# A change to a kernel

A Trainium2 kernel in Tile for eight cores. Each change is traced through the code before it is run; then its result is given, and at the end why.

## The inputs

From the reference program:

~~~python
D_MODEL = 1024
BATCH = 1
SEQ = 1024
DEPTH = 1
HGRN_EXPAND = 128
HGRN_HEADS = D_MODEL // HGRN_EXPAND
HGRN_DK = HGRN_EXPAND
HGRN_DV = D_MODEL // HGRN_HEADS
HGRN_K_WIDTH = HGRN_HEADS * HGRN_DK
HGRN_V_WIDTH = HGRN_HEADS * HGRN_DV
CHUNK = 64
CONV_CH = D_MODEL
CONV_K = 31
D_FF = 2816
FFN_RESIDUAL = 0.5
N_MOD = 9
EPS = 1e-6
IN_SIZES = (HGRN_K_WIDTH, HGRN_K_WIDTH, HGRN_V_WIDTH, HGRN_V_WIDTH, 2 * CONV_CH, D_MODEL, D_MODEL)
IN_WIDTH = sum(IN_SIZES)
IN_SPLITS = tuple(int(s) for s in np.cumsum(IN_SIZES)[:-1])
kernel_name = "hybrid_hgrn2_conformer_macaron_adaln"
_drawn_inputs = setup_float32
def setup_float32(seed: int = 0) -> dict:
    key = jax.random.key(0)
    ks = jax.random.split(key, 24)
    D, L = D_MODEL, DEPTH
    nrm = lambda k, shape, fan_in: jax.random.normal(k, shape, jnp.float32) * (fan_in ** -0.5)
    gain = lambda k, shape: 1.0 + 0.02 * jax.random.normal(k, shape, jnp.float32)
    small = lambda k, shape: 0.02 * jax.random.normal(k, shape, jnp.float32)
    return {
        "x": jax.random.normal(ks[0], (BATCH, SEQ, D), jnp.float32),
        "c": jax.random.normal(ks[1], (BATCH, D), jnp.float32),
        "ada_w": nrm(ks[2], (L, D, N_MOD * D), D),
        "ada_b": small(ks[3], (L, N_MOD * D)),
        "norm_ffn1": gain(ks[4], (L, D)),
        "ffn1_w_in": nrm(ks[5], (L, D, 2 * D_FF), D),
        "ffn1_w_out": nrm(ks[6], (L, D_FF, D), D_FF),
        "norm_mix": gain(ks[7], (L, D)),
        "mix_w_in": nrm(ks[8], (L, D, IN_WIDTH), D),
        "hgrn_lb": 0.1 * jax.random.normal(ks[9], (L + 1, HGRN_K_WIDTH), jnp.float32),
        "hgrn_g": gain(ks[10], (L, HGRN_V_WIDTH)),
        "hgrn_w_o": nrm(ks[11], (L, HGRN_V_WIDTH, D), HGRN_V_WIDTH),
        "conv_w": nrm(ks[12], (L, CONV_K, CONV_CH), CONV_K),
        "conv_b": small(ks[13], (L, CONV_CH)),
        "conv_ln_g": gain(ks[14], (L, CONV_CH)),
        "conv_ln_b": small(ks[15], (L, CONV_CH)),
        "conv_w_o": nrm(ks[16], (L, CONV_CH, D), CONV_CH),
        "mix_w_out": nrm(ks[17], (L, D, D), D),
        "norm_ffn2": gain(ks[18], (L, D)),
        "ffn2_w_in": nrm(ks[19], (L, D, 2 * D_FF), D),
        "ffn2_w_out": nrm(ks[20], (L, D_FF, D), D_FF),
        "norm_final": gain(ks[21], (D,)),
    }
def setup_float32(seed=0):
    import zlib
    import numpy as np
    out = dict(_drawn_inputs(seed))
    spreads = {}
    factors = {'norm_ffn1': 6.824,
     'norm_mix': 7.402,
     'hgrn_lb': 8.0,
     'hgrn_g': 24.258,
     'conv_b': 64.0,
     'conv_ln_g': 64.0,
     'conv_ln_b': 64.0,
     'norm_ffn2': 25.134,
     'norm_final': 7.779}
    for name, (base, spread) in spreads.items():
        noise = np.random.default_rng([zlib.crc32(name.encode()), seed]).standard_normal(out[name].shape)
        drawn = base * np.exp(spread * noise) if base else spread * noise
        out[name] = __import__('jax').numpy.asarray(drawn.astype(out[name].dtype))
    for name, factor in factors.items():
        out[name] = (out[name] * factor).astype(out[name].dtype)
    return out
def setup_inputs():
    return {k: jnp.asarray(v).astype(jnp.bfloat16) for k, v in setup_float32(0).items()}
~~~

## The kernel

This version passes the check below. Parts that the changes do not touch are left out, as marked.

~~~python
from concourse import mybir
from concourse.masks import make_identity
from concourse.replica_groups import get_cc_xor_peer_info
ACT = mybir.ActivationFunctionType
ALU = mybir.AluOpType
BF = mybir.dt.bfloat16
F32 = mybir.dt.float32
GROUPS = [list(range(8))]
P = 128
EPS = 1e-6
LB_FLOOR = 4.5e-5
CORES = ("core_a", "core_b", "hbm")
RING = 18
NB2 = 7
H1_ORDER = (0, 2, 1, 3, 4, 6, 5, 7)
W2_EARLY = 2
def input_shard_spec():
    return {
        "x": (None, ("core_a", "core_b"), None),
        "c": (None, CORES),
        "ada_w": (None, CORES, None),
        "ffn1_w_out": (None, "hbm", None),
        "hgrn_lb": (None, CORES),
        "hgrn_g": (None, CORES),
        "conv_w": (None, None, CORES),
        "conv_b": (None, CORES),
    }
def kernel(tc, ins, outs):
    nc = tc.nc
    ET = mybir.EngineType
# ... lines 31 to 33 left out
    def after(i, dep):
        tc.add_manual_dep(i.ins, dep.ins.name, sync_dep, reason="keep the queue free for an exchange")
    def wdma(out, src, gate=None):
        i = sync.dma_start(out=out, in_=src)
        if gate is not None:
            after(i, gate)
        stream.append(i)
        if len(stream) > 3:
            tc.add_manual_dep(i.ins, stream[-4].ins.name, sync_dep, reason="bounded weight queue")
        return i
# ... lines 44 to 49 left out
    ):
        def mm(name="mm"):
            return pp.tile([P, 512], F32, name=name, tag="mm", bufs=4)
        def tp(name="tp"):
            return pp.tile([P, 8, P], BF, name=name, tag="tp", bufs=2)
        def slot(shape, name):
            t = rp.tile([P, 2048], BF, name=name, tag="w")
            v = t[:]
            if len(shape) == 2:
                return v.rearrange("p (a b) -> p a b", a=shape[0])
            return v.rearrange("p (a b c) -> p a b c", a=shape[0], b=shape[1])
        adaw = ins["ada_w"]
        crow = cp.tile([1, P], BF, name="crow")
        act.dma_start(out=crow[:], in_=ins["c"][:, :])
        a1 = wp.tile([P, 2048], BF, name="a1", tag="f4", bufs=8)
# ... lines 65 to 68 left out
        arow = cp.tile([80, P], BF, name="arow")
        xt = cp.tile([P, 2, 1024], BF, name="xt")
        sync.dma_start(out=xt[:, 0, :], in_=ins["x"][0, _ds(par * P, P), :])
        sync.dma_start(out=xt[:, 1, :], in_=ins["x"][0, _ds(P - par * P, P), :])
        epst = cp.tile([P, 1], F32, name="epst")
        dve.memset(epst[:], EPS)
        warm = cp.tile([P, 1], F32, name="warm")
        act.activation(warm[:], epst[:], ACT.Silu)
        mhalf = cp.tile([P, 1], F32, name="mhalf")
        dve.memset(mhalf[:], -0.5)
        ident = cp.tile([P, P], BF, name="ident")
        make_identity(nc, ident[:])
        pool.dma_start(out=arow[72:80, :], in_=ins["norm_ffn1"][0].rearrange("(k p) -> k p", p=P))
        pool.dma_start(out=arow[0:72, :], in_=ins["ada_b"][0].rearrange("(k p) -> k p", p=P))
        cs32 = cp.tile([P, 1], F32, name="cs32")
        cs = cp.tile([P, 2], BF, name="cs")
# ... lines 85 to 90 left out
        adab = cp.tile([P, 80], F32, name="adab")
        nf1 = adab[:, 72:80]
        modT = cp.tile([P, 72], F32, name="modT")
        modb = cp.tile([P, 72], BF, name="modb")
        def matvec(parts):
            ps = mm("modps")
            chunks = [v[:, i * P : (i + 1) * P] for v in parts for i in range(v.shape[-1] // P)]
            for i, v in enumerate(chunks):
                pe.matmul(ps[:, 2 * i : 2 * i + 2], lhsT=v, rhs=cs[:], start=True, stop=True)
            return ps
        def reduce_mod(ps, n, nm):
            mine = cp.tile([P, n], F32, name=nm + "mine")
            last = dve.tensor_reduce(out=mine[:], in_=ps[:, 0 : 2 * n].rearrange("p (n t) -> p n t", t=2), op=ALU.add, axis=mybir.AxisListType.X)
            return mine, last
        def share_mod(mine, n, nm):
            both = wp.tile([P, 9, n], F32, name=nm + "every", tag="b2", bufs=NB2)
            every = both[:, 0:8, :]
            with tc.collective(replica_groups=GROUPS, shared_outs=[every], sems=1) as cc:
                inc = cc.remote_dma_broadcast_einops(every, mine[:], remote_sem=cc.sems[0], repeat="R p f -> S p R f")
                cc.wait_inc(cc.sems[0], inc, acquire=[every])
            return both
        def add_mod(every, n, base):
            dve.tensor_reduce(out=modT[:, base : base + n], in_=every[:].rearrange("p r f -> p f r"), op=ALU.add, axis=mybir.AxisListType.X)
        def add_bias(every, n, base):
            dve.tensor_copy(every[:, 8, :], adab[:, base : base + n])
        def scale_of(j, g, nm):
            a = cp.tile([P, 8], F32, name=nm)
            dve.scalar_tensor_tensor(out=a[:], in0=modT[:, 8 * j : 8 * j + 8], scalar=1.0, in1=g, op0=ALU.add, op1=ALU.mult)
            return a
        def square_sum(xin, acc):
            junk = wp.tile([P, 1024], BF, name="junk", tag="b2", bufs=NB2)
            return act.activation(junk[:, 0 : xin.shape[-1]], xin, ACT.Square, scale=1.0 / 32, accum_out=acc)
        def split_cols(cols, n, nm):
            hi = cp.tile([P, n], BF, name=nm + "h")
            lo = cp.tile([P, n], BF, name=nm + "l")
            dve.tensor_copy(hi[:], cols)
            dve.tensor_sub(lo[:], cols, hi[:])
            return hi, lo
        def cast_cols(cols, n, nm):
            hi = cp.tile([P, n], BF, name=nm + "h")
            dve.tensor_copy(hi[:], cols)
            return (hi,)
        def spread(parts, n, nm):
            ps = mm(nm)
            for c in range(n):
                for t, v in enumerate(parts):
                    pe.matmul(ps[:, c * P : (c + 1) * P], lhsT=v[:, c : c + 1].to_broadcast([P, P]), rhs=ident[:], start=(t == 0), stop=(t == len(parts) - 1))
            return ps
        def warm_pe(n, lhsT, rhs):
            ps = mm("warm")
            for _ in range(n):
                pe.matmul(ps[:], lhsT=lhsT, rhs=rhs, start=True, stop=True)
        PIECES = ((0, 512), (512, 768), (768, 1024))
        def out_pieces(nm):
            return [mm(nm)[:, 0 : hi - lo] for lo, hi in PIECES]
        def residual_rms(x, ps, res, nm, copy, copy_at, ss_late=False, meanwhile=lambda: None):
            ss = cp.tile([P, 4], F32, name=nm + "ss")
            junk = wp.tile([P, 512], BF, name="junk2", tag="b2", bufs=NB2)
            for n, (a, b_) in enumerate(PIECES):
                dve.tensor_tensor(out=x[:, a:b_], in0=ps[n], in1=res[:, a:b_], op=ALU.add)
                if n < 2 - ss_late:
# ... lines 152 to 156 left out
            if ss_late:
                dve.tensor_scalar(out=ss[:, 2:3], in0=ss[:, 0:1], scalar1=EPS, scalar2=None, op0=ALU.add)
            lo = 512 if ss_late else 768
            dve.tensor_tensor_reduce(out=junk[:, 0 : 1024 - lo], in0=x[:, lo:1024], in1=x[:, lo:1024], scale=1.0 / 1024, scalar=ss[:, 2:3], op0=ALU.mult, op1=ALU.add, accum_out=ss[:, 3:4])
            meanwhile()
            rs = cp.tile([P, 1], F32, name=nm + "rs")
            pool.tensor_tensor(out=rs[:], in0=ss[:, 3:4], in1=mhalf[:], op=ALU.pow)
            for n, (a, b_) in enumerate(PIECES):
                if n != copy_at:
                    copy(a, b_)
            return rs[:]
        def norm_hT(x, ps, res, a, j_sh, outs_, nm, ss_late=False, meanwhile=lambda: None, idle=lambda: None):
            xb = wp.tile([P, 1024], BF, name="xb", tag="b2", bufs=NB2)
            rs = residual_rms(x, ps, res, "r" + nm, lambda lo, hi: act.activation(xb[:, lo:hi], x[:, lo:hi], ACT.Copy), -1, ss_late, meanwhile)
            idle()
            dg = cp.tile([P, P], BF, name="dg" + nm)
            dve.tensor_scalar(out=dg[:], in0=ident[:], scalar1=rs, scalar2=None, op0=ALU.mult)
            ts = [pp.tile([P, 2, P], F32, name="hT" + nm, tag=t, bufs=2) for t in ("tp", "hg", "tp", "hg")]
            for k in range(8):
                pe.matmul(ts[k // 2][:, k % 2, :], lhsT=xb[:, k * P : (k + 1) * P], rhs=dg[:], start=True, stop=True)
            for k in H1_ORDER:
                sh = modT[:, 8 * j_sh + k : 8 * j_sh + k + 1]
                t = ts[k // 2][:, k % 2]
                if k // 2 % 2:
                    act.activation(outs_(k), t, ACT.Identity, bias=sh, scale=a[:, k : k + 1])
                else:
                    dve.tensor_scalar(out=outs_(k), in0=t, scalar1=a[:, k : k + 1], scalar2=sh, op0=ALU.mult, op1=ALU.add)
        h1 = wp.tile([P, 8, 256], BF, name="h1", tag="f4", bufs=8)
        rsx = [cp.tile([P, 1], F32, name=f"rsx{i}") for i in range(2)]
        dg1 = [cp.tile([P, P], BF, name=f"dg1{i}") for i in range(2)]
        with tc.manual_schedule(engines={ET.PE, ET.DVE, ET.Activation}):
            m1_mine, m1_sent = reduce_mod(matvec([a1[:]]), 16, "m1")
            m1 = share_mod(m1_mine, 16, "m1")
            junk = wp.tile([P, 1024], BF, name="junk", tag="b2", bufs=NB2)
            rsp = cp.tile([P, 4], F32, name="rsp")
            def token_ss(i):
                xa, xb_ = xt[:, i, 0:512], xt[:, i, 512:1024]
                dve.tensor_tensor_reduce(out=junk[:, 0:512], in0=xa, in1=xa, scale=1.0 / 1024, scalar=EPS, op0=ALU.mult, op1=ALU.add, accum_out=rsp[:, 2 * i : 2 * i + 1])
                square_sum(xb_, rsp[:, 2 * i + 1 : 2 * i + 2])
                dve.tensor_add(rsx[i][:], rsp[:, 2 * i : 2 * i + 1], rsp[:, 2 * i + 1 : 2 * i + 2])
                return pool.tensor_tensor(out=rsx[i][:], in0=rsx[i][:], in1=mhalf[:], op=ALU.pow)
            token_ss(0)
            warm_pe(4, ident[:], a1[:, 0:512])
# ... lines 200 to 203 left out
            hts = [pp.tile([P, 2, 2, P], F32, name="hT1", tag=t, bufs=2) for t in ("tp", "hg", "tp", "hg")]
# ... lines 205 to 213 left out
            for k in range(8):
                sh, sc = modT[:, k : k + 1], A1[:, k : k + 1]
                t = hts[k // 2][:, k % 2].rearrange("p n t -> p (n t)")
                if k // 2 % 2:
                    act.activation(h1[:, k, :], t, ACT.Identity, bias=sh, scale=sc)
                else:
                    dve.tensor_scalar(out=h1[:, k, :], in0=t, scalar1=sc, scalar2=sh, op0=ALU.mult, op1=ALU.add)
        prow = cp.tile([35, P], BF, name="prow")
        prm = cp.tile([P, 35], F32, name="prm")
        wrow = cp.tile([31, P], BF, name="wrow")
        cbrow = cp.tile([1, P], BF, name="cbrow")
        wrow4 = cp.tile([31, 4, 4, 32], BF, name="wrow4")
        cbrow4 = cp.tile([1, 4, 4, 32], BF, name="cbrow4")
        gfin = cp.tile([P, 1024], BF, name="gfin")
        def late_params():
            for n, key in enumerate(("norm_mix", "norm_ffn2", "conv_ln_g", "conv_ln_b")):
                after(pool.dma_start(out=prow[8 * n : 8 + 8 * n, :], in_=ins[key][0].rearrange("(k p) -> k p", p=P)), rs_last)
            pool.dma_start(out=prow[32:33, :], in_=ins["hgrn_g"][:, :])
            pool.dma_start(out=prow[33:35, :], in_=ins["hgrn_lb"][:, :])
            pool.dma_start(out=wrow[:], in_=ins["conv_w"][0])
            pool.dma_start(out=cbrow[:], in_=ins["conv_b"][:, :])
        nmix, nf2, lng, lnb = (prm[:, 8 * n : 8 + 8 * n] for n in range(4))
        hg = prm[:, 32:33]
        ones = cp.tile([P, P], BF, name="ones")
        after(pool.memset(ones[:], 1.0 / 1024), rs_last)
        ones128 = cp.tile([P, P], BF, name="ones128")
        pool.memset(ones128[:], 1.0 / 128)
        cmask = cp.tile([P, P], BF, name="cmask")
# ... lines 242 to 244 left out
        smask = cp.tile([P, 8, P], F32, name="smask")
        pool.memset(smask[:], 1.0)
        pool.memset(smask[:, :, 0:1], 0.0)
        attS = cp.tile([P, 8, P], BF, name="attS")
        after(pool.memset(attS[:], 0.0), rs_last)
        ux = cp.tile([P, 4, 8 + 256], BF, name="ux")
        after(pool.memset(ux[:, :, 0:8], 0.0), rs_last)
        ux8 = cp.tile([P, 4, 256], BF, name="ux8")
        after(pool.memset(ux8[0:64], 1.0), rs_last)
        flip = cp.tile([31, 31], BF, name="flip")
# ... lines 255 to 257 left out
        i32 = cp.tile([P, 32], BF, name="i32")
# ... lines 259 to 261 left out
        taps = cp.tile([P, 4, 36], F32, name="taps")
        after(pool.memset(taps[:], 0.0), rs_last)
        cd = wp.tile([P, 4, 36, 32], BF, name="cd")
        def conv_rows():
            pps = tp("pps")
            pe.transpose(pps[:, 0, 0:35], prow[:], ident[0:35, 0:35])
            dve.tensor_copy(prm[:], pps[:, 0, 0:35])
            for src, dst, n in ((wrow, wrow4, 31), (cbrow, cbrow4, 1)):
                dve.tensor_copy(dst[:], src[:].rearrange("k (g c) -> k g c", g=4).unsqueeze(2).to_broadcast([n, 4, 4, 32]))
        def conv_taps():
            tps = pp.tile([P, 512], F32, name="tps", tag="tp", bufs=2)
            for g in range(4):
                pe.matmul(tps[:, 31 * g : 31 * g + 31], lhsT=wrow4[:, g].rearrange("k p c -> k (p c)"),
                          rhs=flip[:], start=True, stop=True)
            for p in range(4):
                dve.tensor_scalar(out=taps[32 * p : 32 * p + 32, :, p : p + 31],
                                      in0=tps[32 * p : 32 * p + 32, 0:124].rearrange("p (g j) -> p g j", g=4),
                                      scalar1=0.5, scalar2=None, op0=ALU.mult)
        def conv_matrix(g):
            pool.tensor_tensor(out=cd[:, g], in0=taps[:, g, :].unsqueeze(2).to_broadcast([P, 36, 32]),
                              in1=i32[:].unsqueeze(1).to_broadcast([P, 36, 32]), op=ALU.mult)
        def gate_rows(j, scale, nm, meanwhile=lambda ps: None):
            g = cp.tile([P, 1024], BF, name=nm)
            pss = [mm(nm), mm(nm)]
            for h in range(2):
                for k in range(4):
                    q = 8 * j + 4 * h + k
                    pe.matmul(pss[h][:, k * P : (k + 1) * P], lhsT=modb[:, q : q + 1].to_broadcast([P, P]), rhs=ident[:], start=True, stop=True)
            meanwhile(pss)
            for h in range(2):
                act.activation(g[:, h * 512 : (h + 1) * 512], pss[h][:], ACT.Copy, scale=scale)
            return g
        def load_rows(src, nchunk, nm):
            res = []
            for c in range(0, nchunk, 2):
                v = slot((2, 1024), f"{nm}{c}")
                wdma(v, src[c * P : (c + 2) * P, :].rearrange("(a p) b -> p a b", p=P))
                res += [v[:, 0, :], v[:, 1, :]]
            return res
        def load_out(src, nchunk, nm, spare=0):
            res = []
            for c in range(0, nchunk, 2):
                n = min(2, nchunk - c)
                if c < 2 * spare:
                    t = wp.tile([P, 2048], BF, name=f"{nm}{c}", tag="f4", bufs=8)
                else:
                    t = rp.tile([P, 2048], BF, name=f"{nm}{c}", tag="w")
                v = t[:, 0 : n * 1024].rearrange("p (a b) -> p a b", a=n)
                wdma(v, src[c * P : (c + n) * P, :].rearrange("(a p) b -> p a b", p=P))
                res += [v[:, a, :] for a in range(n)]
            return res
        def scale_wo1(cs_):
            for c in cs_:
                (pool if c in (1, 5) else dve).tensor_tensor(out=wo1[c], in0=wo1[c], in1=gr1[:], op=ALU.mult)
# ... lines 316 to 318 left out
        gT = wp.tile([P, 11, 256], BF, name="gT", tag="gT")
        a2 = wp.tile([P, 1024], BF, name="a2", tag="b2", bufs=NB2)
        a3 = wp.tile([P, 2048], BF, name="a3", tag="hl", bufs=2)
        a4 = [wp.tile([P, 2048], BF, name="a4", tag="f4", bufs=8) for _ in range(2)]
        w1s = []
        def load_w1(g):
            fw = 256 if g < 5 else 128
            for s in range(2):
                t = rp.tile([P, 2048], BF, name=f"w1_{g}_{s}", tag="w")
                v = t[:, 0 : 8 * fw].rearrange("p (k c) -> p k c", k=8)
                src = w1[0, :, _ds(par * 1408 + (s * 2816 + g * 256), fw)].rearrange("(k p) c -> p k c", p=P)
                wdma(v, src, gate=m1_sent if (g, s) == (0, 0) else None)
                w1s.append(v)
        for g in range(6):
# ... lines 333 to 345 left out
            def f1_part(ps, f, s, k):
                pe.matmul(ps[:, s * 256 : s * 256 + 256], lhsT=sl[s][:, k, f * P : (f + 1) * P], rhs=h1[:, k, :],
                          start=(k == H1_ORDER[0]), stop=(k == H1_ORDER[-1]))
# ... lines 349 to 353 left out
            for f in range(fw // P):
# ... lines 355 to 361 left out
                sa = wp.tile([P, 256], F32, name="sa", tag="b2", bufs=NB2)
# ... lines 363 to 388 left out
        def load_gate_part(c, kh, ks_, gate=None):
            if (c, kh) not in wgs:
                wgs[c, kh] = slot((4, 512), f"wg{c}{kh}")
            k0, k1 = ks_[0], ks_[-1] + 1
            wdma(wgs[c, kh][:, k0:k1, :], wm[0, kh * 512 + k0 * P : kh * 512 + k1 * P, 6144 + c * 512 : 6656 + c * 512].rearrange("(k p) c -> p k c", p=P), gate=gate)
        def load_gates(c, halves=(0, 1)):
            for kh in halves:
                load_gate_part(c, kh, range(4))
        wmix = {}
        def load_mix(pair, gate=None):
            v = slot((2, 8, P), "wm" + pair[0])
            for n, key in enumerate(pair):
                off = {"q": 0, "f": 1024, "i": 2048, "og": 3072, "ua": 4096, "ub": 5120}[key]
                wdma(v[:, n], wm[0, :, _ds(pid * P + off, P)].rearrange("(k p) c -> p k c", p=P), gate=gate if n == 0 else None)
                wmix[key] = v[:, n]
        load_gate_part(0, 0, range(2))
        part = wp.tile([P, 1024], BF, name="part", tag="b2", bufs=NB2)
        recv = wp.tile([P, 1024], BF, name="recv", tag="b2", bufs=NB2)
        po = [mm("po1"), mm("po1")]
        for c in range(11):
            for h in range(2):
                pe.matmul(po[h][:], lhsT=gT[:, c, 128:256], rhs=wo1[c][:, h * 512 : h * 512 + 512], start=(c == 0), stop=(c == 10))
        act.activation(part[:, 0:512], po[0][:], ACT.Copy)
        part_ready = dve.tensor_copy(part[:, 512:1024], po[1][:])
        load_gate_part(0, 0, range(2, 4), gate=part_ready)
# ... lines 414 to 416 left out
        with tc.collective(replica_groups=GROUPS, shared_outs=[recv[:]], sems=1, stream="pair") as cc:
# ... lines 418 to 422 left out
        hall = [wp.tile([P, 8, 4, P], BF, name="hall", tag="hl", bufs=2) for _ in range(2)]
        m4 = wp.tile([P, 8, 32], F32, name="m4every", tag="b2", bufs=NB2)
        h2_share = tc.collective(replica_groups=GROUPS, shared_outs=[m4[:]] + [t[:] for t in hall], sems=3)
        cc = h2_share.__enter__()
        po = out_pieces("po2")
        for ps, (lo, hi) in zip(po, PIECES):
            for c in range(11):
                pe.matmul(ps, lhsT=gT[:, c, 0:128], rhs=wo1[c][:, lo:hi], start=(c == 0), stop=(c == 10))
        m4_ps = matvec([t[:] for t in a4])
        warm_pe(4, ident[:], xt[:, 0, 0:512])
# ... lines 433 to 435 left out
        rx = wp.tile([P, 1024], F32, name="rx", tag="f4", bufs=8)
        for h in range(2):
            dve.tensor_tensor(out=rx[:, h * 512 : h * 512 + 512], in0=recv[:, h * 512 : h * 512 + 512], in1=xt[:, 0, h * 512 : h * 512 + 512], op=ALU.add)
        x1 = wp.tile([P, 1024], F32, name="x1", tag="f4", bufs=8)
        h2 = wp.tile([P, 8, P], BF, name="h2", tag="b2", bufs=NB2)
# ... lines 441 to 445 left out
        cc.wait_inc(cc.sems[2], inc[0], acquire=[m4[:]])
# ... lines 447 to 454 left out
        tg = wp.tile([P, 2048], BF, name="tg", tag="f4", bufs=8)
        def merge_gate_ks(ps, c, ks_):
            for k in ks_:
                pe.matmul(ps[:], lhsT=h2[:, k, :], rhs=wgs[c, k // 4][:, k % 4, :], start=(k == 0), stop=(k == 7))
            if 7 in ks_:
                act.activation(tg[:, c * 512 : (c + 1) * 512], ps[:], ACT.Tanh, scale=0.5)
        def merge_gate_part(ps, c, i):
            merge_gate_ks(ps, c, range(4 * i, 4 * i + 4))
        def merge_gate(c):
            ps = mm("gg")
            for i in range(2):
                merge_gate_part(ps, c, i)
        merge_gate(0)
        ggp = pp.tile([P, 512], F32, name="ggp", tag="hg", bufs=2)
# ... lines 469 to 471 left out
        hg2 = cp.tile([P, 1], F32, name="hg2")
        dve.tensor_scalar(out=hg2[:], in0=hg, scalar1=0.5, scalar2=None, op0=ALU.mult)
        def proj_part(ps, key, h, i):
            for k in range(4):
                first_proj.append(pe.matmul(ps[:], lhsT=wmix[key][:, 4 * i + k, :], rhs=hall[i][:, 4 * h : 4 * h + 4, k, :],
                                            start=(i == 0 and k == 0), stop=(i == 1 and k == 3)))
        def proj(key, h):
            if (key, h) in early:
                return early[key, h]
            ps = mm("pj" + key)
            for i in range(2):
                proj_part(ps, key, h, i)
            return ps
# ... lines 485 to 488 left out
        def W(name, dt=BF, tag=None):
            return wp.tile([P, 1024], dt, name=name, tag="b2" if dt == BF else "f4", bufs=NB2 if dt == BF else 8)
        def own(name):
            return wp.tile([P, 1024], BF, name=name)
        H = lambda t, h: t[:, h * 512 : (h + 1) * 512]
        lbs = cp.tile([P, 8], F32, name="lbs")
        dve.tensor_sub(lbs[:, 0:1], prm[:, 33:34], prm[:, 34:35])
        act.activation(lbs[:, 1:2], lbs[:, 0:1], ACT.Tanh, scale=0.5)
        dve.tensor_scalar(out=lbs[:, 2:3], in0=lbs[:, 1:2], scalar1=-0.25, scalar2=0.25, op0=ALU.mult, op1=ALU.add)
        dve.tensor_scalar(out=lbs[:, 3:4], in0=lbs[:, 2:3], scalar1=-1.0, scalar2=None, op0=ALU.mult)
# ... lines 499 to 502 left out
        for h in range(2):
            act.activation(H(th, h), proj("f", h)[:], ACT.Tanh, scale=0.5)
        lf = W("lf", F32)
        act.activation(lf[:], th[:], ACT.Ln, scale=lbs[:, 2:3], bias=lbs[:, 5:6])
        kk = own("kk")
        dve.tensor_scalar(out=kk[:], in0=th[:], scalar1=lbs[:, 3:4], scalar2=lbs[:, 2:3], op0=ALU.mult, op1=ALU.add)
# ... lines 509 to 516 left out
        def gated(key, out):
            for h in range(2):
                ps = proj(key, h)
                t = wp.tile([P, 512], F32, name="tg" + key, tag="b2", bufs=NB2)
                act.activation(t[:], ps[:], ACT.Tanh, scale=0.5)
                dve.scalar_tensor_tensor(out=H(out, h), in0=t[:], scalar=1.0, in1=ps[:], op0=ALU.add, op1=ALU.mult)
        qs = own("qs")
        gated("q", qs)
        tub = W("tub")
        for h in range(2):
            act.activation(H(tub, h), proj("ub", h)[:], ACT.Tanh, scale=0.5)
        u4 = wp.tile([P, 4, 256], BF, name="u4", tag="b2", bufs=NB2)
        for h in range(2):
# ... lines 530 to 536 left out
        vt = wp.tile([P, 8, P], BF, name="vt")
        for h in range(2):
            ps = mm("v")
            for c in range(4):
                for k in range(8):
                    pe.matmul(ps[:, c * P : (c + 1) * P], lhsT=hall[k // 4][:, 4 * h + c, k % 4, :], rhs=wmix["i"][:, k, :], start=(k == 0), stop=(k == 7))
            act.activation(vt[:, 4 * h : 4 * h + 4, :], ps[:].rearrange("p (c d) -> p c d", c=4), ACT.Copy, scale=0.5 * float(P) ** -0.5)
        def E(name):
            return wp.tile([P, 1024], BF, name=name, tag="he", bufs=3)
        def X(name):
            return wp.tile([P, 1024], BF, name=name, tag="hx", bufs=6)
        def rel(L, at, nm, eng):
            n = 1024 // L
            bv = b[:].rearrange("p (n l) -> p n l", l=L)
            d = wp.tile([P, 1024], F32, name=nm, tag="f4", bufs=8)
            dv = d[:].rearrange("p (n l) -> p n l", l=L)
            ref = bv[:, :, at : at + 1].to_broadcast([P, n, L])
            eng.tensor_tensor(out=dv, in0=bv, in1=ref, op=ALU.subtract)
            return d, dv
        ek = E("ek")
        for c in range(8):
            act.activation(ek[:, c * P : (c + 1) * P], b[:, c * P : (c + 1) * P], ACT.Exp, scale=-1.0, bias=b[:, c * P + 127 : c * P + 128])
        kh = X("kh")
        dve.tensor_tensor(out=kh[:], in0=kk[:], in1=ek[:], op=ALU.mult)
# ... lines 561 to 565 left out
        ek0 = E("ek0")
        act.activation(ek0[:], dd[:], ACT.Exp, scale=-1.0)
        k0 = X("k0")
        dve.tensor_tensor(out=k0[:], in0=kk[:], in1=ek0[:], op=ALU.mult)
        att = [pp.tile([P, 512], F32, name="att", tag="hg", bufs=2) for _ in range(2)]
        A = lambda c: att[c // 4][:, (c % 4) * P : (c % 4 + 1) * P]
        for c in range(8):
            pe.matmul(A(c), lhsT=k0[:, c * P : (c + 1) * P], rhs=q0[:, c * P : (c + 1) * P], start=True, stop=True, skip_group_check=True)
        for L in (128, 64, 32):
# ... lines 575 to 578 left out
            act.activation(ev[:, :, Hh:], dv[:, :, Hh:], ACT.Exp)
            act.activation(ev[:, :, :Hh], dv[:, :, :Hh], ACT.Exp, scale=-1.0)
            x = X(f"x{L}")
            xv = x[:].rearrange("p (n l) -> p n l", l=L)
# ... lines 583 to 597 left out
        dec = cp.tile([P, 8], F32, name="dec")
# ... lines 599 to 604 left out
        khT = wp.tile([P, 8, P], BF, name="khT", tag="he", bufs=3)
        act.activation(khT[:], khp[:], ACT.Copy)
        U = [pp.tile([P, 512], F32, name="U", tag="hg", bufs=2) for _ in range(2)]
        for c in range(7):
            pe.matmul(U[c // 4][:, (c % 4) * P : (c % 4 + 1) * P], lhsT=khT[:, c, :], rhs=vt[:, c, :], start=True, stop=True)
        S = wp.tile([P, 8, P], F32, name="S", tag="f4", bufs=8)
        Sb = wp.tile([P, 8, P], BF, name="Sb", tag="he", bufs=3)
        for c in range(1, 8):
# ... lines 613 to 617 left out
            if c in (3, 7):
                lo = 1 if c == 3 else 4
                pool.tensor_copy(Sb[:, lo : c + 1, :], S[:, lo : c + 1, :])
        og = own("og")
        gated("og", og)
        yo = wp.tile([P, 2, 1024], BF, name="yo", tag="gT")
        yc, oA = yo[:, 0, :], yo[:, 1, :]
        ycv = yc.rearrange("c (n r) -> c r n", r=4)
        for g in range(4):
            py = (pp.tile([P, 512], F32, name="cv", tag="tp", bufs=2) if g < 2 else mm("cv"))[:, 0:256]
# ... lines 628 to 630 left out
            for r in range(4):
                dst, src = ycv[32 * g : 32 * g + 32, r, :], py[32 * r : 32 * r + 32, :]
                if g % 2:
                    yc_last = dve.tensor_copy(dst, src)
                else:
                    act.activation(dst, src, ACT.Copy)
        yall = wp.tile([P, 8, P], BF, name="yall", tag="hx", bufs=6)
        oall = wp.tile([P, 8, P], BF, name="oall", tag="hx", bufs=6)
        sent = cp.tile([P, 1], F32, name="sent")
        branch_share = tc.collective(replica_groups=GROUPS, shared_outs=[yall[:], oall[:]], sems=2, stream="conv")
        bcc = branch_share.__enter__()
        def a2a(n, dst, src):
            inc = bcc.remote_dma_broadcast_einops(dst[:], src, remote_sem=bcc.sems[n], rearrange="R p S f -> S p R f")
            mark = pool.memset(sent[:], 0.0)
            bcc.wait_inc(bcc.sems[n], inc, acquire=[dst[:]])
            return mark
        a2a(0, yall, yc.rearrange("p (s t) -> p s t", s=8))
        w2 = ins["ffn2_w_in"]
        w2_list = [(g, sd, k0_) for g in range(6) for sd in range(2) for k0_ in range(0, 8, 4 if g < 5 else 8)]
        w2s = {}
        def load_w2(n, gate=None):
            for g, sd, k0_ in w2_list[len(w2s) : len(w2s) + n]:
                fw = 512 if g < 5 else 256
                kper = 2048 // fw
                v = slot((kper, fw), f"w2_{g}_{sd}_{k0_}")
                lo = sd * 2816 + g * 512
                wdma(v, w2[0, k0_ * P : (k0_ + kper) * P, lo : lo + fw].rearrange("(k p) c -> p k c", p=P), gate=gate)
                gate = None
                w2s[g, sd, k0_] = v
        wco = load_rows(ins["conv_w_o"][0], 8, "wco")
        wmo = load_rows(ins["mix_w_out"][0], 8, "wmo")
        for c in range(8):
            (pool if c % 2 else dve).tensor_tensor(out=wmo[c], in0=wmo[c], in1=gr2[:], op=ALU.mult)
        who = []
        for i in range(2):
            t = wp.tile([P, 4, 1024], BF, name="who", tag="hl", bufs=2)
            for n in range(2):
                r0 = 512 * i + 256 * n
                wdma(t[:, 2 * n : 2 * n + 2, :], ins["hgrn_w_o"][0, r0 : r0 + 256, :].rearrange("(a p) b -> p a b", p=P))
            who += [t[:, n, :] for n in range(4)]
        load_w2(1)
        load_w2(1, gate=yc_last)
        with tc.manual_schedule(engines={ET.PE, ET.DVE, ET.Activation, ET.Pool}):
            oq = W("oq", F32)
            hrs = [cp.tile([P, 4], F32, name=f"hrs{h}") for h in range(2)]
            os_, hms = [], []
            for h in range(2):
                o = mm("o")
                for c in range(4 * h, 4 * h + 4):
                    oc = o[:, (c % 4) * P : (c % 4 + 1) * P]
                    pe.matmul(oc, lhsT=vt[:, c, :], rhs=attS[:, c, :], start=True, stop=(c == 0))
                    if c:
                        pe.matmul(oc, lhsT=Sb[:, c, :], rhs=qh[:, c * P : (c + 1) * P], start=False, stop=True)
                sq = wp.tile([P, 512], BF, name="sq", tag="hx", bufs=6)
                act.activation(sq[:], o[:], ACT.Square)
                os_.append((o, sq))
            gg2 = mm("gg")
            merge_gate_ks(gg2, 2, range(2))
            for h, (o, sq) in enumerate(os_):
                ms = pp.tile([P, 512], F32, name="hms", tag="hg", bufs=2)
                for c in range(4):
                    pe.matmul(ms[:, c : c + 1], lhsT=sq[:, c * P : (c + 1) * P], rhs=ones128[:, 0:1], start=True, stop=True)
                if h == 0:
                    merge_gate_ks(gg2, 2, range(2, 3))
                dve.tensor_scalar(out=hrs[h][:], in0=ms[:, 0:4], scalar1=EPS, scalar2=None, op0=ALU.add)
                pool.tensor_tensor(out=hrs[h][:], in0=hrs[h][:], in1=mhalf[:].to_broadcast([P, 4]), op=ALU.pow)
                dve.scalar_tensor_tensor(out=H(oq, h), in0=H(og, h), scalar=hg2[:], in1=o[:], op0=ALU.mult, op1=ALU.mult)
            merge_gate_ks(gg2, 2, range(3, 8))
            hparts = [cast_cols(hrs[h][:], 4, f"hr{h}") for h in range(2)]
            gg3 = None
            for h in range(2):
                ps = spread(hparts[h], 4, f"hr{h}")
                if h == 0:
                    gg3 = mm("gg")
                    merge_gate_ks(gg3, 3, range(2))
                oA_last = dve.tensor_tensor(out=H(oA, h), in0=H(oq, h), in1=ps[:], op=ALU.mult)
            o_sent = a2a(1, oall, oA.rearrange("p (s t) -> p s t", s=8))
            branch_share.__exit__(None, None, None)
            merge_gate_ks(gg3, 3, range(2, 8))
            ysq = wp.tile([P, 8, P], BF, name="ysq", tag="b2", bufs=NB2)
            dve.tensor_tensor(out=ysq[:], in0=yall[:], in1=yall[:], op=ALU.mult)
            lst = pp.tile([P, 512], F32, name="lst", tag="hg", bufs=2)
            for n, src in enumerate((yall, ysq)):
                for c in range(8):
                    pe.matmul(lst[:, n : n + 1], lhsT=src[:, c, :], rhs=ones[:, 0:1], start=(c == 0), stop=(c == 7))
            lm = cp.tile([P, 2], F32, name="lm")
            dve.tensor_copy(lm[:, 0:1], lst[:, 0:1])
            lv = cp.tile([P, 1], F32, name="lv")
            dve.tensor_tensor(out=lv[:], in0=lm[:, 0:1], in1=lm[:, 0:1], op=ALU.mult)
            dve.scalar_tensor_tensor(out=lv[:], in0=lst[:, 1:2], scalar=EPS, in1=lv[:], op0=ALU.add, op1=ALU.subtract)
            dve.tensor_scalar(out=lv[:], in0=lv[:], scalar1=EPS, scalar2=None, op0=ALU.max)
            pool.tensor_tensor(out=lm[:, 1:2], in0=lv[:], in1=mhalf[:], op=ALU.pow)
            ya = [mm("ya"), mm("ya")]
            ya_first = []
            def proj_a(cs_):
                for c in cs_:
                    for h in range(2):
                        i = pe.matmul(ya[h][:], lhsT=oall[:, c, :], rhs=who[c][:, h * 512 : h * 512 + 512], start=(c == 0), stop=(c == 7))
                        ya_first.append(i)
            proj_a(range(3))
            lb_ = spread(split_cols(lm[:], 2, "lr"), 2, "lr")
            proj_a(range(3, 8))
            yz = wp.tile([P, 8, P], F32, name="yz", tag="f4", bufs=8)
            ys = wp.tile([P, 8, P], BF, name="ys", tag="b2", bufs=NB2)
            for c0, c1 in ((0, 2), (2, 4), (4, 8)):
                yh, n = yz[:, c0:c1, :], c1 - c0
                dve.tensor_tensor(out=yh, in0=yall[:, c0:c1, :], in1=lb_[:, 0:P].unsqueeze(1).to_broadcast([P, n, P]), op=ALU.subtract)
                dve.tensor_tensor(out=yh, in0=yh, in1=lb_[:, P : 2 * P].unsqueeze(1).to_broadcast([P, n, P]), op=ALU.mult)
                for c in range(c0, c1):
                    act.activation(ys[:, c, :], yz[:, c, :], ACT.Silu, bias=lnb[:, c : c + 1], scale=lng[:, c : c + 1])
            mg = W("mg", F32)
            for h in range(2):
                dve.scalar_tensor_tensor(out=H(mg, h), in0=H(tg, h), scalar=1.0, in1=ya[h][:], op0=ALU.add, op1=ALU.mult)
            yb = [mm("yb"), mm("yb")]
            mb = W("mb", F32)
            mgb = W("mgb")
            mts = [tp("mt"), tp("mt")]
            mT = wp.tile([P, 8, P], BF, name="mT", tag="b2", bufs=NB2)
            pm = out_pieces("pm")
            def proj_b(h, cs_):
                for c in cs_:
                    pe.matmul(yb[h][:], lhsT=ys[:, c, :], rhs=wco[c][:, h * 512 : h * 512 + 512], start=(c == 0), stop=(c == 7))
            def merge_half(h):
                dve.scalar_tensor_tensor(out=H(mb, h), in0=tg[:, 1024 + h * 512 : 1536 + h * 512], scalar=1.0, in1=yb[h][:], op0=ALU.add, op1=ALU.mult)
                dve.tensor_tensor(out=H(mgb, h), in0=H(mb, h), in1=H(mg, h), op=ALU.add)
            def to_mT(q):
                for k in range(4):
                    pe.transpose(mts[q][:, k, :], mgb[:, (4 * q + k) * P : (4 * q + k + 1) * P], ident[:])
                act.activation(mT[:, 4 * q : 4 * q + 4, :], mts[q][:, 0:4, :], ACT.Copy)
            def proj_m(n, cs_):
                lo, hi = PIECES[n]
                for c in cs_:
                    pe.matmul(pm[n], lhsT=mT[:, c, :], rhs=wmo[c][:, lo:hi], start=(c == 0), stop=(c == 7))
            proj_b(0, range(8))
            merge_half(0)
            proj_b(1, range(5))
            to_mT(0)
            proj_b(1, range(5, 8))
            merge_half(1)
            proj_m(0, range(4))
            proj_m(1, range(2))
            to_mT(1)
            proj_m(1, range(2, 4))
            proj_m(2, range(4))
            for n in range(3):
                proj_m(n, range(4, 8))
            x2 = W("x2", F32)
            h3 = wp.tile([P, 8, P], BF, name="h3", tag="b2", bufs=NB2)
            gr3 = gate_rows(8, 0.5, "gr3", lambda ps: norm_hT(x2, pm, x1, A3, 6, lambda k: h3[:, k, :], "3", ss_late=True, idle=lambda: warm_pe(7, ident[:], oall[:, 0:4, :])))
        g2T = wp.tile([P, 22, P], BF, name="g2T", tag="gT")
        for g in range(6):
            fw = 512 if g < 5 else 256
            kper = 2048 // fw
            pss = []
            for sd in range(2):
                for k0_ in range(0, 8, kper):
                    if (g, sd, k0_) not in w2s:
                        load_w2(1, gate=o_sent if len(w2s) == W2_EARLY else None)
                pss.append([w2s[g, sd, k0_] for k0_ in range(0, 8, kper)])
            nf = fw // P
            ps = [mm("f2"), mm("f2")]
            for f in range(nf):
                for s in range(2):
                    for k in range(8):
                        pe.matmul(ps[s][:, f * P : (f + 1) * P], lhsT=pss[s][k // kper][:, k % kper, f * P : (f + 1) * P], rhs=h3[:, k, :],
                                  start=(k == 0), stop=(k == 7))
            sa = wp.tile([P, 512], F32, name="sa2", tag="b2", bufs=NB2)
            act.activation(sa[:, 0:fw], ps[0][:, 0:fw], ACT.Silu)
            dve.tensor_tensor(out=g2T[:, 4 * g : 4 * g + nf, :], in0=sa[:, 0:fw].rearrange("p (f t) -> p f t", f=nf),
                              in1=ps[1][:, 0:fw].rearrange("p (f t) -> p f t", f=nf), op=ALU.mult)
        wo2 = load_out(ins["ffn2_w_out"][0], 18, "wo2", spare=4)
        for c in range(18):
            dve.tensor_tensor(out=wo2[c], in0=wo2[c], in1=gr3[:], op=ALU.mult)
        wl = []
        for h in range(2):
            v = slot((4, 512), f"wo2l{h}")
            wdma(v, ins["ffn2_w_out"][0, 18 * P : 22 * P, h * 512 : h * 512 + 512].rearrange("(a p) b -> p a b", p=P))
            wl.append(v)
        sync.dma_start(out=gfin[:], in_=ins["norm_final"][:].unsqueeze(0).to_broadcast([P, 1024]))
        for h, lo, hi in ((0, 0, 256), (0, 256, 512), (1, 512, 768), (1, 768, 1024)):
            v = wl[h][:, :, lo - 512 * h : hi - 512 * h]
            dve.tensor_tensor(out=v, in0=v, in1=gr3[:, lo:hi].unsqueeze(1).to_broadcast([P, 4, hi - lo]), op=ALU.mult)
        def wo2_part(n, c):
            lo, hi = PIECES[n]
            if c < 18:
                return wo2[c][:, lo:hi]
            return wl[lo // 512][:, c - 18, lo % 512 : lo % 512 + hi - lo]
        po = out_pieces("po3")
        with tc.manual_schedule(engines={ET.PE}):
            for n, cs_ in ((0, range(14)), (1, range(14)), (2, range(14)), (0, range(14, 22)), (1, range(14, 22)), (2, range(14, 22))):
                for c in cs_:
                    pe.matmul(po[n], lhsT=g2T[:, c, :], rhs=wo2_part(n, c), start=(c == 0), stop=(c == 21))
        x3 = W("x3", F32, "tS")
        xg = W("xg", F32)
        xo = W("xo", BF)
        with tc.manual_schedule(engines={ET.DVE, ET.Activation, ET.Pool}):
            ss3 = cp.tile([P, 4], F32, name="ss3")
            rs3 = cp.tile([P, 1], F32, name="rs3")
            junk3 = wp.tile([P, 256], BF, name="junk3", tag="b2", bufs=NB2)
            def add_x2(n):
                lo, hi = PIECES[n]
                dve.tensor_tensor(out=x3[:, lo:hi], in0=po[n], in1=x2[:, lo:hi], op=ALU.add)
            def times_gain(n):
                lo, hi = PIECES[n]
                dve.tensor_tensor(out=xg[:, lo:hi], in0=x3[:, lo:hi], in1=gfin[:, lo:hi], op=ALU.mult)
            add_x2(0)
            square_sum(x3[:, 0:512], ss3[:, 0:1])
            add_x2(1)
            square_sum(x3[:, 512:768], ss3[:, 1:2])
            times_gain(0)
            dve.tensor_scalar(out=ss3[:, 2:3], in0=ss3[:, 1:2], scalar1=ss3[:, 0:1], scalar2=EPS, op0=ALU.add, op1=ALU.add)
            add_x2(2)
            dve.tensor_tensor_reduce(out=junk3[:], in0=x3[:, 768:1024], in1=x3[:, 768:1024], scale=1.0 / 1024, scalar=ss3[:, 2:3], op0=ALU.mult, op1=ALU.add, accum_out=ss3[:, 3:4])
            pool.tensor_tensor(out=rs3[:], in0=ss3[:, 3:4], in1=mhalf[:], op=ALU.pow)
            times_gain(2)
            times_gain(1)
            dve.tensor_scalar(out=xo[:, 0:768], in0=xg[:, 0:768], scalar1=rs3[:], scalar2=None, op0=ALU.mult)
            act.activation(xo[:, 768:1024], xg[:, 768:1024], ACT.Copy, scale=rs3[:])
        xall = [wp.tile([P, 4, 1024], BF, name="xall", tag="hl", bufs=2) for _ in range(2)]
        for r in range(1, 8):
            pool.memset(xall[r // 4][:, r % 4, :], 0.0)
        with tc.collective(replica_groups=GROUPS, shared_outs=[t[:] for t in xall], sems=7, stream="out") as cc:
            for arm in tc.SwitchCoreId([mybir.EngineType.Pool], n=128):
                rank = arm.logical % 8
                if rank == 0:
                    cc.wait_entry_barrier(synchronizes=[t[:] for t in xall])
                    for r in range(1, 8):
                        sender = get_cc_xor_peer_info(arm.logical + r, r, node_id_4=arm.node_id_4)
                        cc.wait_inc(cc.sems[r - 1], sender.peer_dma_mask.bit_count(), acquire=[xall[r // 4][:, r % 4, :]])
                else:
                    root = get_cc_xor_peer_info(arm.logical, rank, node_id_4=arm.node_id_4)
                    cc.remote_dma(xall[rank // 4][:, rank % 4, :], xo[:], remote_sem=cc.sems[rank - 1], pid=root.peer_pid,
                                  routing_id=root.peer_routing_id, dma_engine_mask=root.peer_dma_mask)
        act.dma_start(out=outs[0][0, 0:P, :], in_=xo[:])
        for r in range(1, 8):
            (act if r % 2 == 0 else sync).dma_start(out=outs[0][0, r * P : (r + 1) * P, :], in_=xall[r // 4][:, r % 4, :])
def _ds(start, size):
    import concourse.bass as bass
    return bass.ds(start, size)
~~~

## The check

Each version is built for the chip and then run in the instruction-level simulator with its race detector on. The run must end, and the outputs must be finite and agree with the reference within bounds. A version can fail by a data race, a semaphore race, a deadlock, NaN or inf, wrong values, a read of memory that it has not written, or a refusal by the build. The simulator fills memory that was never written with NaN and refuses most reads of bytes that still belong to an earlier tile. Tile gives a tile its slot at its first write; tiles of one tag take their slots in the order in which the code first writes them, while other ready work may be reordered; a deadlock over slots is found when the kernel is built. The race detector takes semaphore waits and drains, with what follows from them, as order. Queue order serves between TensorE's matmuls and transposes, except in the row-tile case below; on another engine it does not order a compute instruction's write after an earlier compute instruction's read, whatever the distance. It also counts as data races, when nothing orders them, two engines on one PSUM bank and 32-partition quadrant, reads included; two matmuls from different row tiles of one tiling mode into one bank and quadrant; and two Pool instructions in which different Q7 cores both read or both write the same 16 partitions, the cores being counted from each operand's start partition. A wait on an engine's compute instruction covers its earlier compute instructions. Most reads of SBUF or PSUM bytes last written under another tensor's name are refused, padding included.

## Change 1, to the kernel above

~~~diff
--- before.py
+++ after.py
@@ -841,7 +841,7 @@
             dve.tensor_scalar(out=ss3[:, 2:3], in0=ss3[:, 1:2], scalar1=ss3[:, 0:1], scalar2=EPS, op0=ALU.add, op1=ALU.add)
             add_x2(2)
             dve.tensor_tensor_reduce(out=junk3[:], in0=x3[:, 768:1024], in1=x3[:, 768:1024], scale=1.0 / 1024, scalar=ss3[:, 2:3], op0=ALU.mult, op1=ALU.add, accum_out=ss3[:, 3:4])
-            pool.tensor_tensor(out=rs3[:], in0=ss3[:, 3:4], in1=mhalf[:], op=ALU.pow)
+            pool.tensor_scalar(out=rs3[:], in0=ss3[:, 3:4], scalar1=-0.5, scalar2=None, op0=ALU.pow)
             times_gain(2)
             times_gain(1)
             dve.tensor_scalar(out=xo[:, 0:768], in0=xg[:, 0:768], scalar1=rs3[:], scalar2=None, op0=ALU.mult)
~~~

### Trace

1. The diff has one hunk. In the final norm, `pool.tensor_tensor(out=rs3[:], in0=ss3[:, 3:4], in1=mhalf[:], op=ALU.pow)` becomes `pool.tensor_scalar(out=rs3[:], in0=ss3[:, 3:4], scalar1=-0.5, scalar2=None, op0=ALU.pow)`. It touches `rs3` ([P, 1] F32, written), `ss3[:, 3:4]` ([P, 1] F32, read) and `mhalf` (no longer read here). No PSUM bank, semaphore, tag or loop index changes.

2. Values. `mhalf` is filled by `dve.memset(mhalf[:], -0.5)`, F32, 128 partitions. The old operation computes `ss3[:, 3]` raised to -0.5 on each partition. The new one takes in0 as the base and the immediate -0.5 as the exponent. Could the operands be swapped? The other `tensor_scalar` calls take in0 first: `scalar1=sc, scalar2=sh, op0=ALU.mult, op1=ALU.add` yields in0 * sc + sh. No reverse flag is given, so the base stays `ss3`. -0.5 is exact in fp32, and an instruction immediate is fp32. The result is the same number.

3. Is the base positive and finite? Column 0 is the sum of squares over 0:512, since `square_sum` scales by 1/32 and so each square by 1/1024. Column 1 covers 512:768. Column 2 is `ss3[:, 1:2] + ss3[:, 0:1] + EPS`. Column 3 is the accumulation over 768:1024 started from column 2. Thus column 3 is the mean square plus 1e-6, above zero, and its power -0.5 is finite.

4. Operand legality. Pool may not touch PSUM. `ss3` and `rs3` come from `cp.tile(...)`; `ss3[:, 2:3]` serves as a scalar operand and `cp` also holds SBUF tiles filled by DMA such as `xt` and `prow`, which PSUM could not be. Both operands are therefore in SBUF, at element-aligned F32 addresses: column 3 is 12 bytes into its row. Shapes are [128, 1] to [128, 1].

5. Does Pool take a tensor-scalar form with pow? The printed Pool instructions are `tensor_tensor`, with pow among its operations, `tensor_copy`, `memset` and DMA starts; no printed line uses `pool.tensor_scalar`. The Trainium skill does not say that Pool rejects this form, nor that it accepts pow with an immediate. The immediate -0.5 is an ordinary float, and `scalar2=None` with only op0 is the form used on DVE, for example `scalar1=0.5, scalar2=None, op0=ALU.mult`. Pool already evaluates pow on fp32 SBUF data four times elsewhere in the printed code. What remains is a residual doubt about a builder check, not a printed conflict.

6. Ordering into the instruction. The producer of column 3 is the DVE `tensor_tensor_reduce(... accum_out=ss3[:, 3:4])`. Tile tracks the read of `ss3` after that write and emits the semaphore wait, whichever instruction performs the read. Column 2, read by that reduce, is written by DVE, and columns 0 and 1 by ACT; these edges are untouched.

7. Ordering out of it. `rs3` is read by DVE in `dve.tensor_scalar(out=xo[:, 0:768], ... scalar1=rs3[:])` and by ACT in `act.activation(xo[:, 768:1024], ..., scale=rs3[:])`. Both follow in code and access the tracked tile, so each gets a wait on the Pool write. The Pool instruction keeps its place under `manual_schedule(engines={ET.DVE, ET.Activation, ET.Pool})`. With `times_gain(2)` and `times_gain(1)` between on DVE and no dependence of Pool on them, no cycle forms.

8. Pool neighbours. After the changed instruction come the `xall` memsets, `pool.memset(xall[r // 4][:, r % 4, :], 0.0)`, on different bytes. Could two Q7 cores meet on the same 16 partitions? `ss3`, `rs3` and `xall` all start at partition 0 and span 128, so core k serves partitions 16k to 16k+15 in each. The mapping agrees, as it did before.

9. Does losing the read of `mhalf` remove a needed wait? `mhalf` is written once, near the start, and never rewritten; its earlier readers are `token_ss`, `residual_rms`, the `hrs` loop and `lm`. The dropped edge was only from that early DVE memset. The wait on the reduce covers earlier DVE instructions as well, so no order is lost. `mhalf` itself stays live for its other readers, and no slot size changes.

10. Forecast. Arithmetic, operands, ordering and partition ownership all agree with the old instruction. The riskiest new access is the Pool read of `ss3[:, 3:4]` with an immediate exponent; its data order is closed by the tracked dependence on the `tensor_tensor_reduce` that writes `accum_out=ss3[:, 3:4]`. A refusal of pow in this form by the build is the only remaining risk, and no printed line supports it. The version is expected to pass.

Verdict before the run: it passes the check (chance of passing: 80 in 100).

### Result

The version was refused by the build.

~~~text
AssertionError: tensor_scalar on nc.gpsimd: op0=pow and op1=bypass must each be one of bypass, add, subtract, mult, max, min, is_equal, is_gt, is_ge, is_le, is_lt, the Pool engine's TENSOR_SCALAR op set (neuron-cc: NCC_IXCG966 "Instruction engine check failed (Pool)"; a bit-vector op pair is a Vector-engine-only form there, NCC_IBIR766). not_equal and the bit-vector ops run on nc.vector.tensor_scalar; divide, pow, mod and abs_max on neither engine's tensor_scalar
~~~

## Trying a fix

The build refuses the changed line `pool.tensor_scalar(out=rs3[:], in0=ss3[:, 3:4], scalar1=-0.5, scalar2=None, op0=ALU.pow)`: op0=pow lies outside the Pool engine's TENSOR_SCALAR op set, while op1=bypass is inside it. Step 5 left this as a doubt. The old line used pow as a `tensor_tensor`, which the passing kernel shows Pool accepts. Moving the call to `dve` would not help, since the message puts pow on neither engine's `tensor_scalar`. A repair has to give `rs3` the power -0.5 of `ss3[:, 3:4]` with the exponent as an immediate and without `mhalf`. For a positive base that is exp(-0.5 * ln(base)): `ACT.Ln`, then `ACT.Exp` with `scale=-0.5`. Restoring `tensor_tensor` with `mhalf` would undo the change. No other printed `tensor_scalar` uses pow.

~~~diff
--- before.py
+++ after.py
@@ -842,5 +842,6 @@
             add_x2(2)
             dve.tensor_tensor_reduce(out=junk3[:], in0=x3[:, 768:1024], in1=x3[:, 768:1024], scale=1.0 / 1024, scalar=ss3[:, 2:3], op0=ALU.mult, op1=ALU.add, accum_out=ss3[:, 3:4])
-            pool.tensor_scalar(out=rs3[:], in0=ss3[:, 3:4], scalar1=-0.5, scalar2=None, op0=ALU.pow)
+            act.activation(rs3[:], ss3[:, 3:4], ACT.Ln)
+            act.activation(rs3[:], rs3[:], ACT.Exp, scale=-0.5)
             times_gain(2)
             times_gain(1)
~~~

No refused operation remains: `ACT.Ln` and `ACT.Exp` with immediate scale are both used elsewhere in the kernel. The base is a mean square plus `EPS`, so the logarithm is finite, and the table error is far below the bfloat16 rounding of `xo`. Tile orders the reduce before `Ln`, `Ln` before `Exp`, and `Exp` before both readers of `rs3`. No tile is added. Small risks are the in-place activation and a manual schedule that names Pool without a Pool instruction in it. Chance of passing: 88 in 100.

The patched version passed the check.

The run confirms that `rs3` can be computed from an immediate exponent without `mhalf`. The patch cures the refusal for the check; it was not run on a chip. It gives up the Pool placement and takes one instruction more: `ACT` now runs two in place of one on Pool. The printed `ACT.Ln` takes `scale=lbs[:, 2:3]`, a column; of the two functions, only `ACT.Exp` is printed with an immediate scale, `scale=-1.0`. No other printed place needs mending.

## Why change 1 failed

The rule comes from the build's message: the set of allowed operations belongs to the instruction and the engine together, and is tested when the instruction is built, before values, shapes or memory matter. Before the change the line was protected because it used pow in `pool.tensor_tensor`, with the exponent held in a tile.

On a chip. The build refuses this version, so no program exists and nothing reaches a chip.

The trace in hindsight. Step 5 went wrong. It asked the right question and noted that "no printed line uses `pool.tensor_scalar`", then leaned on "Pool already evaluates pow on fp32 SBUF data four times elsewhere". Those uses are all `pool.tensor_tensor`; it was assumed without a check that an operation legal in one Pool instruction is legal in another. Step 10 then set against the refusal only that "no printed line supports it".

The printed code held a strong hint: in the printed lines `mhalf` is a [P, 1] tile filled with -0.5 that serves only as the exponent of Pool pow calls, even stretched by `mhalf[:].to_broadcast([P, 4])`, where an immediate would need no tile. Every `tensor_scalar` printed in the kernel before the change uses add, mult or max. The hint does not prove the rule, which the message states.

Step 4 tested memory and alignment but not the operation. The patched version keeps the immediate exponent by leaving `tensor_scalar` altogether, which the steps never weighed. Steps 2, 3 and 6 to 8 hold but did not reach the cause.

To carry over. When a change moves an ALU operation to another instruction or another engine, check that operation against the set of the new pair: on Pool, pow passes in `tensor_tensor` and is refused in `tensor_scalar`, and by the message the Vector engine's `tensor_scalar` does not take it either.
